# A change to a kernel

A Trainium2 kernel in Tile. Each change is traced through the code before it is run; then its result is given, and at the end why.

## The inputs

From the reference program:

~~~python
D_MODEL = 1024
BATCH = 1
SEQ = 256
DEPTH = 2
GRID_W = 64
CTX_LEN = 256
Q_BLOCK = 128
ROPE_THETA = 10000.0
EPS = 1e-6
SSM_EXPAND = 2
SSM_D_INNER = SSM_EXPAND * D_MODEL
SSM_HEAD_DIM = 64
SSM_HEADS = SSM_D_INNER // SSM_HEAD_DIM
SSM_GROUPS = 4
SSM_STATE = 128
SSM_CONV = 5
SSM_CHUNK = 128
SSM_BC = SSM_GROUPS * SSM_STATE
SSM_CONV_DIM = SSM_D_INNER + 2 * SSM_BC
GQA_HEAD_DIM = 128
GQA_HEADS = D_MODEL // GQA_HEAD_DIM
GQA_KV_HEADS = 2
GQA_GROUP = GQA_HEADS // GQA_KV_HEADS
GQA_WIDTH = GQA_HEADS * GQA_HEAD_DIM
GQA_KV_WIDTH = GQA_KV_HEADS * GQA_HEAD_DIM
DIFF_HEAD_DIM = 64
DIFF_HEADS = D_MODEL // (2 * DIFF_HEAD_DIM)
DIFF_QK_WIDTH = DIFF_HEADS * 2 * DIFF_HEAD_DIM
DIFF_V_WIDTH = DIFF_HEADS * 2 * DIFF_HEAD_DIM
N_BRANCHES = 3
FFN_HIDDEN = int(math.ceil(8 * D_MODEL / 3 / 256)) * 256
DEEPNORM_ALPHA = (2 * DEPTH) ** 0.25
DEEPNORM_BETA = (8 * DEPTH) ** -0.25
IN_WIDTH = sum(IN_SIZES)
IN_OFFSETS = tuple(int(o) for o in np.cumsum(IN_SIZES)[:-1])
~~~

The reference program's inputs, by name, type and shape:

~~~text
x: float32 [1, 256, 1024]
c: float32 [1, 1024]
ctx: float32 [1, 256, 1024]
c_ctx: float32 [1024]
ada_w: float32 [2, 1024, 6144]
ada_b: float32 [2, 6144]
w_in: float32 [2, 1024, 12864]
b_gate: float32 [2, 3072]
ssm_conv_w: float32 [2, 5, 3072]
ssm_conv_b: float32 [2, 3072]
ssm_dt_bias: float32 [2, 2, 32]
ssm_a_log: float32 [2, 2, 32]
ssm_d: float32 [2, 32]
ssm_norm_w: float32 [2, 2048]
w_ssm_out: float32 [2, 2048, 1024]
gqa_q_norm: float32 [2, 128]
gqa_k_norm: float32 [2, 128]
w_gqa_out: float32 [2, 1024, 1024]
diff_lambda: float32 [2, 4, 64]
diff_norm_w: float32 [2, 128]
w_diff_out: float32 [2, 1024, 1024]
w_o: float32 [2, 1024, 1024]
ln1_g: float32 [2, 1024]
ln1_b: float32 [2, 1024]
ffn_w_in: float32 [2, 1024, 5632]
ffn_w_out: float32 [2, 2816, 1024]
ln2_g: float32 [2, 1024]
ln2_b: float32 [2, 1024]
~~~

## The kernel

This version passes the check below. Parts that the changes do not touch are left out, as marked.

~~~python
import heapq
import math
import numpy as np
import concourse.bass as bass
import concourse.tile as tile
from concourse import mybir
F32 = mybir.dt.float32
F32R = mybir.dt.float32r
AF = mybir.ActivationFunctionType
ALU = mybir.AluOpType
AX = mybir.AxisListType
PSUM = bass.MemoryType.PSUM
DRAM = bass.MemoryType.DRAM
D = 1024
NT = 512
NL = 256
DEPTH = 2
KT = D // 128
GRID_W = 64
ROPE_THETA = 10000.0
EPS = 1e-6
HID = 2816
ALPHA = (2 * DEPTH) ** 0.25
O_Z, O_XS, O_B, O_C, O_DT = 0, 2048, 4096, 4608, 5120
O_GQ, O_GK, O_GV = 5184, 6208, 6464
O_DQ, O_DK, O_DV, O_GATE = 6720, 7744, 8768, 9792
C_ADAB, C_BG, C_CB, C_NW, C_G1, C_B1 = 0, 48, 72, 96, 112, 120
C_CW, C_G2, C_B2, C_DW, C_QN, C_KN, C_D = 128, 248, 256, 264, 265, 266, 267
NPAR = 283
NCONST = 6 * 128 + 4 * 256 + 2
FREE, TO_PE, TICK = 250, 270, 10240 / 3
HOP, SLACK = 250, 30000
CAP = {"raw": 6, "wh": 4, "wl": 4, "d": 4, "ada": 1, "row": 8, "yr": 3, "xa": 3, "re": 4}
RATIO = (1.4, 1.4)
SIZES = {"cst": 1, "w4": 14, "s2": 67, "misc": 4, "tiny": 40, "ps": 8}
def host_constants():
    def tables(head_dim):
        d_axis = head_dim // 2
        inv = ROPE_THETA ** (-np.arange(0, d_axis, 2, dtype=np.float32) / np.float32(d_axis))
        inv = inv.astype(np.float32)
        t = np.arange(NL)
        r = (t // GRID_W).astype(np.float32)[:, None] * inv
        c = (t % GRID_W).astype(np.float32)[:, None] * inv
        ang = np.concatenate([r, r, c, c], axis=-1)
        reps = 128 // head_dim
        return (np.tile(np.cos(ang).T, (reps, 1)).astype(np.float32),
                np.tile(np.sin(ang).T, (reps, 1)).astype(np.float32))
    def rotation(head_dim):
        q = head_dim // 4
        m = np.zeros((128, 128), np.float32)
        for b in range(0, 128, 2 * q):
            for i in range(q):
                m[b + q + i, b + i] = -1.0
                m[b + i, b + q + i] = 1.0
        return m
    cg, sg = tables(128)
    cd, sd = tables(64)
    up = np.triu(np.ones((128, 128), np.float32))
    sel = np.zeros((128, 2), np.float32)
    for g in range(4):
        for r in range(2):
            sel[32 * g + r, r] = 1.0
    parts = [np.eye(128, dtype=np.float32), up, np.ascontiguousarray(up.T), np.ones((128, 128), np.float32),
             rotation(128), rotation(64), cg, sg, cd, sd, sel]
    return np.ascontiguousarray(np.concatenate(parts, axis=1))
class View:
    __slots__ = ("buf", "ops", "shape", "box", "dims")
    def __init__(self, buf, ops, shape, box, dims):
        self.buf, self.ops, self.shape, self.box, self.dims = buf, ops, tuple(shape), box, dims
    def _with(self, op, shape, dims=None):
        return View(self.buf, self.ops + (op,), shape, self.box, dims)
    def __getitem__(self, key):
        if not isinstance(key, tuple):
            key = (key,)
        shape, dims, box = [], [], list(self.box)
        for n, k in enumerate(key):
            if isinstance(k, int):
                lo, hi = k, k + 1
            else:
                lo, hi, _ = k.indices(self.shape[n])
# ... lines 81 to 90 left out
    def rearrange(self, pattern, **sizes):
        lhs, rhs = pattern.split("->")
        def parse(t):
            out, group = [], None
            for w in t.replace("(", " ( ").replace(")", " ) ").split():
                if w == "(":
                    group = []
                elif w == ")":
                    out.append(group)
                    group = None
                elif group is not None:
                    group.append(w)
                else:
                    out.append([w])
            return out
        size = dict(sizes)
        for names, d in zip(parse(lhs), self.shape):
            known = math.prod(size[n] for n in names if n in size)
            for n in names:
                if n not in size:
                    size[n] = d // known
        return self._with(("rearrange", pattern, sizes), [math.prod(size[n] for n in g) for g in parse(rhs)])
    def unsqueeze(self, d):
        s = list(self.shape)
        s.insert(d, 1)
        return self._with(("unsqueeze", d), s)
    def to_broadcast(self, shape):
        return self._with(("to_broadcast", shape), shape)
    def bitcast(self, dt):
        return self._with(("bitcast", dt), self.shape, self.dims)
    def dt(self):
        return next((op[1] for op in reversed(self.ops) if op[0] == "bitcast"), self.buf.dt)
# ... lines 123 to 132 left out
class Buf:
    __slots__ = ("cls", "shape", "dt", "tag", "cap", "first", "last", "left", "writes", "reads", "ap", "held",
                 "seq", "groups", "units", "slot")
    def __init__(self, cls, shape, dt, tag, cap):
        self.cls, self.shape, self.dt, self.tag, self.cap = cls, shape, dt, tag, cap
        self.first = self.last = None
        self.left, self.held, self.ap = 0, False, None
        self.units, self.slot = 1, None
        if cls == "s2":
            n = math.prod(shape[1:])
            self.units = 4 if n > 256 else 2 if n > 128 else 1
        self.writes, self.reads, self.groups = [], [], []
def _overlap(a, b):
    return all(x0 < y1 and y0 < x1 for (x0, x1), (y0, y1) in zip(a, b))
def _covers(a, b):
    return all(x0 <= y0 and y1 <= x1 for (x0, x1), (y0, y1) in zip(a, b))
# ... lines 149 to 151 left out
class Plan:
    def __init__(self, sizes):
        self.sizes = sizes
        self.ops, self.bufs = [], []
        self.shift, self.open, self.spent = 0, None, {"PE": 0}
        self.vector, self.scalar = _Eng(self, "DVE", "vector"), _Eng(self, "Act", "scalar")
        self.tensor, self.gpsimd = _Eng(self, "PE", "tensor"), _Eng(self, "Pool", "gpsimd")
        self.sync = _Eng(self, "SP", "sync")
    def tile(self, cls, shape, dt, tag=None, cap=None):
        b = Buf(cls, list(shape), dt, tag, cap)
        b.seq = len(self.bufs)
        self.bufs.append(b)
        return View(b, (), shape, tuple((0, s) for s in shape), list(range(len(shape))))
    @staticmethod
    def free(v):
        return math.prod(v.shape[1:])
    def cost(self, eng, fn, out, ins, kw):
        n = self.free(out) if isinstance(out, View) else 0
        src = ins[0] if ins else None
# ... lines 171 to 196 left out
    def strips(self):
        return _Strips(self)
    def record(self, eng, fn, args, kw):
        outs, ins = [], []
        rest = list(args)
# ... lines 202 to 261 left out
    def schedule(self):
        ops = self.ops
        n = len(ops)
        for op in ops:
            op.succs = []
        for k, op in enumerate(ops):
            op.need = len(op.preds)
            op.ready = 0.0
            for j in op.preds:
                ops[j].succs.append(k)
        v, at = 0.0, []
        for op in ops:
            at.append(v)
            if op.eng == "PE":
                v += op.dur
        for k in range(n - 1, -1, -1):
            op = ops[k]
            hop = 2950 + op.nbytes / 360 if op.nbytes else op.dur + HOP
            last = at[k] if op.eng == "PE" else at[k] + SLACK
            op.prio = min([last] + [ops[j].prio - hop for j in op.succs])
        load = {c: np.zeros(n + 1, np.int32) for c in self.sizes}
        for b in self.bufs:
            if b.first is not None and b.cls in load:
                load[b.cls][b.first:b.last + 1] += b.units
        room = {c: 4 * s if c == "s2" else s for c, s in self.sizes.items()}
        for c, s in room.items():
            assert load[c].max() <= s, (c, int(load[c].max()), s, int(load[c].argmax()))
        used = {c: 0 for c in self.sizes}
        maps = [[0, 0, None] for _ in range(self.sizes["s2"])]
        count, fifo = {}, {}
        for b in self.bufs:
            if b.first is not None and b.cap:
                fifo.setdefault((b.cls, b.tag), []).append(b)
        for v in fifo.values():
# ... lines 296 to 308 left out
        cols, strip = {}, False
# ... lines 310 to 354 left out
        def fits(new):
            for c in set(b.cls for b in new):
                u = sum(b.units for b in new if b.cls == c)
                if used[c] + u > room[c] or (c == "s2" and u > 4 * sum(not bits for bits, _, _ in maps)):
                    return False
            return True
        def drop(b):
            used[b.cls] -= b.units
            load[b.cls][0:b.last + 1] -= b.units
            if b.cls == "s2":
                maps[b.slot[0]][0] &= ~(((1 << b.units) - 1) << b.slot[1])
            if b.cap:
                count[(b.cls, b.tag)] -= 1
        left = n
        while left:
            while wait and wait[0][0] <= t:
                k = heapq.heappop(wait)[1]
                heapq.heappush(ready[ops[k].eng], (ops[k].prio, k))
# ... lines 373 to 458 left out
        def real(v):
            if isinstance(v, View):
                if v.buf.ap is None:
                    v.buf.ap = make_tile(v.buf)
                return v.real()
            return v
        attr = {"PE": nc.tensor, "DVE": nc.vector, "Act": nc.scalar, "Pool": nc.gpsimd, "SP": nc.sync}
# ... lines 466 to 469 left out
class _Eng:
    def __init__(self, plan, eng, name):
        self._plan, self._eng = plan, eng
    def __getattr__(self, fn):
        return lambda *args, **kw: self._plan.record(self._eng, fn, args, kw)
class _Strips:
    def __init__(self, plan):
        self.plan = plan
    def __enter__(self):
        self.plan.open = Op()
        self.plan.open.calls = []
    def __exit__(self, *_):
        self.plan.open = None
def trunk(tc, x, c, cx, c_ctx, ada_w, ada_b, w_in, b_gate, conv_w, conv_b, dt_bias, a_log, ssm_d, norm_w,
          w_ssm_out, q_norm, k_norm, w_gqa_out, diff_lambda, diff_w, w_diff_out, w_o, ln1_g, ln1_b,
          ffn_w_in, ffn_w_out, ln2_g, ln2_b, consts, out):
    plan = Plan(SIZES)
    V, A, T, G, S = plan.vector, plan.scalar, plan.tensor, plan.gpsimd, plan.sync
    def t2(n=512, dt=F32, tag=None, cap=None):
        return plan.tile("s2", [128, n], dt, tag, cap)
    def t1(n=256, dt=F32, tag=None, cap=None):
        return plan.tile("s2", [128, n], dt, tag, cap)
    def th(n=128, tag=None, cap=None):
        return plan.tile("s2", [128, n], F32, tag, cap)
    def tiny(n, p=128):
        return plan.tile("tiny", [p, n], F32)
    def psum(tag=None, cap=None):
        return plan.tile("ps", [128, 512], F32, tag, cap)
    def psd():
        return psum("d", CAP["d"])
    def dram(shape):
        return plan.tile("dram", shape, F32)
    cst = plan.tile("cst", [128, NCONST], F32)
    S.dma_start(out=cst, in_=consts)
    ident, up, lo, ones, rotg, rotd = [cst[:, i * 128:(i + 1) * 128] for i in range(6)]
    cosg, sing, cosd, sind = [cst[:, 768 + i * 256:1024 + i * 256] for i in range(4)]
    sel = cst[:, 1792:1794]
    eps = tiny(1)
    V.memset(eps, EPS)
    def transpose(o, i):
        T.transpose(o, i, ident[:i.shape[0], :i.shape[0]])
    def load_raw(src, kt, cols):
        raw = plan.tile("w4", [128, kt, cols], F32, "raw", CAP["raw"])
        S.dma_start(out=raw, in_=src.rearrange("(k p) c -> p k c", p=128))
        return raw
    def load_w(src, kt, cols):
        raw = load_raw(src, kt, cols)
        wh = plan.tile("w4", [128, kt, cols], F32R, "wh", CAP["wh"])
        wl = plan.tile("w4", [128, kt, cols], F32R, "wl", CAP["wl"])
        A.copy(wh, raw)
        V.tensor_sub(wl, raw, wh.bitcast(F32))
        return wh, wl
    def dense(ps, w, kn, xs, first=True, last=True, c0=0, cols=128):
        wh, wl = w
        s = slice(c0, c0 + cols)
        for k in range(kn):
            xh, xl = xs(k)
            T.matmul(ps, wh[:, k, s], xh, start=first and k == 0, stop=False)
            T.matmul(ps, wh[:, k, s], xl, start=False, stop=False)
            T.matmul(ps, wl[:, k, s], xh, start=False, stop=last and k == kn - 1)
    def split(h, l, src):
        A.copy(h, src)
        V.tensor_sub(l, src, h.bitcast(F32))
    def sigmoid(o, src, bias=0.0):
        A.activation(o, src, AF.Exp, scale=-1.0, bias=bias)
        A.activation(o, o, AF.Ln, bias=1.0)
        A.activation(o, o, AF.Exp, scale=-1.0)
    def rsqrt(o, src, n):
        A.activation(o, src, AF.Ln, bias=eps, scale=1.0 / n)
        A.activation(o, o, AF.Exp, scale=-0.5)
    def mm3(ps, ah, al, bh, bl, start, stop):
        T.matmul(ps, ah, bh, start=start, stop=False)
        T.matmul(ps, ah, bl, start=False, stop=False)
        T.matmul(ps, al, bh, start=False, stop=stop)
    par, lam, nega, ada = {}, {}, {}, {}
    def cond_vectors():
        crow = th()
        S.dma_start(out=crow[0:8, :], in_=c.rearrange("o (k p) -> (o k) p", p=128))
        S.dma_start(out=crow[8:16, :], in_=c_ctx.rearrange("(k p) -> k p", p=128))
        ps = psum()
        transpose(ps[:, 0:16], crow[0:16, :])
        craw, csl = tiny(16), tiny(16)
        V.tensor_copy(craw, ps[:, 0:16])
        sigmoid(csl, craw)
        V.tensor_tensor(csl, csl, craw, ALU.mult)
        sc = t1().rearrange("p (k c) -> p k c", c=32)
        V.memset(sc, 0.0)
        for r in range(2):
            V.tensor_copy(sc[:, :, r:r + 1], csl[:, r * 8:r * 8 + 8].unsqueeze(2))
        return sc
    def load_params(i):
        rows = [th(), th(), th()]
        r2 = lambda a: a.rearrange("(k p) -> k p", p=128)
        for o, n, src in ((C_ADAB, 48, r2(ada_b[i])), (C_BG, 24, r2(b_gate[i])), (C_CB, 24, r2(conv_b[i])),
                          (C_NW, 16, r2(norm_w[i])), (C_G1, 8, r2(ln1_g[i])), (C_B1, 8, r2(ln1_b[i]))):
            G.dma_start(out=rows[0][o:o + n, :], in_=src)
        G.dma_start(out=rows[1][0:120, :], in_=conv_w[i].rearrange("k (j p) -> (k j) p", p=128))
        G.dma_start(out=rows[1][120:128, :], in_=r2(ln2_g[i]))
        G.dma_start(out=rows[2][0:8, :], in_=r2(ln2_b[i]))
        G.dma_start(out=rows[2][8:9, :], in_=diff_w[i:i + 1, :])
        G.dma_start(out=rows[2][9:10, :], in_=q_norm[i:i + 1, :])
        G.dma_start(out=rows[2][10:11, :], in_=k_norm[i:i + 1, :])
        dc = tiny(2, 16)
        G.dma_start(out=dc, in_=ssm_d[i].rearrange("(j h) -> j h", h=2))
        drow = th()[0:16, :]
        V.tensor_copy(drow.rearrange("j (h p) -> j h p", h=2), dc.unsqueeze(2).to_broadcast([16, 2, 64]))
        ps = psum()
        transpose(ps[:, 0:128], rows[0])
        transpose(ps[:, 128:256], rows[1])
        transpose(ps[:, 256:267], rows[2][0:11, :])
        transpose(ps[:, 267:283], drow)
        p = plan.tile("misc", [128, NPAR], F32)
        V.tensor_copy(p, ps[:, 0:NPAR])
        V.tensor_scalar(p[:, C_BG:C_CB], p[:, C_BG:C_CB], -1.0, None, ALU.mult)
        lam_init = 0.8 - 0.6 * math.exp(-0.3 * i)
        V.tensor_scalar(p[:, C_DW:C_DW + 1], p[:, C_DW:C_DW + 1], 1.0 - lam_init, None, ALU.mult)
        par[i] = p
        na = tiny(2, 64)
        G.dma_start(out=na[:, 0:1], in_=a_log[i].rearrange("t h -> (t h)").unsqueeze(1))
        G.dma_start(out=na[:, 1:2], in_=dt_bias[i].rearrange("t h -> (t h)").unsqueeze(1))
        A.activation(na[:, 0:1], na[:, 0:1], AF.Exp)
        nega[i] = na
        dl = t1()[0:1, :].rearrange("o (a b) -> o a b", b=64)
        G.dma_start(out=dl, in_=diff_lambda[i:i + 1])
        pr = th()[0:1, :].rearrange("o (a b) -> o a b", b=64)
        sm = tiny(4, 1)
        for j in range(2):
            V.tensor_tensor(pr[:, j, :], dl[:, 2 * j, :], dl[:, 2 * j + 1, :], ALU.mult)
        V.tensor_reduce(sm[:, 0:2], pr, AX.X, ALU.add)
        A.activation(sm[:, 0:2], sm[:, 0:2], AF.Exp)
        V.tensor_sub(sm[:, 2:3], sm[:, 1:2], sm[:, 0:1])
        V.tensor_scalar(sm[:, 2:3], sm[:, 2:3], -lam_init, None, ALU.add)
        psl = psum()
        T.matmul(psl[:, 0:1], ones[0:1, :], sm[:, 2:3], start=True, stop=True)
        nl = tiny(1)
        V.tensor_copy(nl, psl[:, 0:1])
        lam[i] = nl
    def make_ada(i, cc):
        if i not in ada:
            ada[i] = plan.tile("misc", [128, 48, 2], F32)
        ps = psum("ada", CAP["ada"])
        ws = []
        for u in range(4):
            ws.append(load_raw(ada_w[i][u * 256:(u + 1) * 256, cc * 512:(cc + 1) * 512], 2, 512))
            if u % 2 == 1:
                with plan.strips():
                    for g in range(4):
                        k = 2 * u - 2 + g
                        T.matmul(ps[32 * g:32 * g + 32, :], scT[:, k, :], ws[k // 2][:, k % 2, :],
                                 start=(u == 1), stop=(u == 3), tile_position=(0, 32 * g))
        ev = t2()
        A.copy(ev, ps)
        psT = psum()
        for q in range(4):
            transpose(psT[:, q * 128:(q + 1) * 128], ev[:, q * 128:(q + 1) * 128])
        tot = tiny(8).rearrange("p (b r) -> p b r", r=2)
        V.tensor_reduce(tot, psT.rearrange("p (b g r) -> p b r g", g=4, r=32)[:, :, 0:2, :], AX.X, ALU.add)
        b0 = 4 * cc
        bias = par[i][:, C_ADAB + b0:C_ADAB + b0 + 4].unsqueeze(2).to_broadcast([128, 4, 2])
        V.tensor_tensor(ada[i][:, b0:b0 + 4, :], tot, bias, ALU.add)
    def mod_cols(i, m, gb):
        t = plan.tile("tiny", [128, 2, 2, KT], F32)
        for r in range(2):
            sc = ada[i][:, (m + 1) * 8:(m + 2) * 8, r]
            sh = ada[i][:, m * 8:(m + 1) * 8, r]
            V.tensor_scalar(t[:, 0, r, :], sc, 1.0, None, ALU.add)
            if gb is None:
                V.tensor_copy(t[:, 1, r, :], sh)
            else:
                g0, b0, p = gb
                V.tensor_tensor(t[:, 1, r, :], t[:, 0, r, :], p[:, b0:b0 + 8], ALU.mult)
                V.tensor_tensor(t[:, 1, r, :], t[:, 1, r, :], sh, ALU.add)
                V.tensor_tensor(t[:, 0, r, :], t[:, 0, r, :], p[:, g0:g0 + 8], ALU.mult)
        return t
    def alpha_cols(i, g0, b0):
        t = plan.tile("tiny", [128, 2, KT], F32)
        V.tensor_scalar(t[:, 0, :], par[i][:, g0:g0 + 8], ALPHA, None, ALU.mult)
        V.tensor_scalar(t[:, 1, :], par[i][:, b0:b0 + 8], ALPHA, None, ALU.mult)
        return t
    scT = cond_vectors()
    load_params(0)
    for cc in range(4):
        make_ada(0, cc)
    mc0 = mod_cols(0, 0, None)
    xa_d = dram([KT, 128, NT])
    xT = [(t2(NT, F32R), t2(NT, F32R)) for _ in range(KT)]
    for t in range(4):
        r = 1 if t < 2 else 0
        src = (cx if t < 2 else x)[0, (t % 2) * 128:(t % 2) * 128 + 128, :]
        ts_ = slice(t * 128, (t + 1) * 128)
        for q in range(2):
            xt = t2()
            S.dma_start(out=xt, in_=src[:, q * 512:(q + 1) * 512])
            ps = psum()
            for j in range(4):
                transpose(ps[:, j * 128:(j + 1) * 128], xt[:, j * 128:(j + 1) * 128])
            xa = t2()
            A.mul(xa, ps, ALPHA)
            G.dma_start(out=xa_d[4 * q:4 * q + 4, :, ts_].rearrange("k p c -> p k c"),
                        in_=xa.rearrange("p (k c) -> p k c", c=128))
            for j in range(4):
                d = 4 * q + j
                v = th()
                V.tensor_scalar(v, ps[:, j * 128:(j + 1) * 128], mc0[:, 0, r, d:d + 1], mc0[:, 1, r, d:d + 1],
                                ALU.mult, ALU.add)
                split(xT[d][0][:, ts_], xT[d][1][:, ts_], v)
    for i in range(DEPTH):
        need_ctx = i < DEPTH - 1
        T0 = 0 if need_ctx else NL
        TN = NT - T0
        P, W = par[i], w_in[i]
        segs = [(0, 1), (256, 0)] if need_ctx else [(256, 0)]
        groups = ([(0, 256)] if need_ctx else []) + [(256, 512)]
        y_d = dram([32, 128, NT])
        f_d = dram([64, NT])
        def xcols(a, b):
            return lambda k: (xT[k][0][:, a:b], xT[k][1][:, a:b])
        def proj(col, a, cols=128, halves=False):
            w = load_w(W[:, col:col + cols], KT, cols)
            ps = psd()
            if halves and a == 0:
                dense(ps[0:cols, 0:256], w, KT, xcols(0, 256), cols=cols)
                dense(ps[0:cols, 256:512], w, KT, xcols(256, 512), cols=cols)
            else:
                dense(ps[0:cols, 0:NT - a], w, KT, xcols(a, NT), cols=cols)
            return ps
        h8 = lambda a: a.rearrange("p (h d) -> p h d", d=64)
        h4 = lambda a: a.rearrange("p (h t) -> p h t", t=128)
        fl = lambda a: a.rearrange("p c h -> p (c h)")
        tok = lambda: plan.tile("s2", [128, 4, 64], F32)
        adt_tok, dt_tok, f_tok, nf_tok, wdec, etot = [tok() for _ in range(6)]
        def do_dt():
            ps = proj(O_DT, 0, cols=64, halves=True)
            xx, e, z, pl = [t2()[0:64] for _ in range(4)]
            V.tensor_scalar(xx, ps[0:64], nega[i][:, 1:2], None, ALU.add)
            A.activation(e, xx, AF.Abs)
            A.activation(e, e, AF.Exp, scale=-1.0)
            V.tensor_scalar(xx, xx, 0.0, None, ALU.max)
            V.tensor_scalar(z, e, 2.0, None, ALU.add)
            V.reciprocal(z, z)
            V.tensor_tensor(z, z, e, ALU.mult)
            V.tensor_tensor(e, z, z, ALU.mult)
            V.tensor_scalar(pl, e, 1.0 / 17, None, ALU.mult)
            for k in (15, 13, 11, 9, 7, 5, 3):
                V.scalar_tensor_tensor(pl, pl, 1.0 / k, e, ALU.add, ALU.mult)
            V.scalar_tensor_tensor(pl, pl, 1.0, z, ALU.add, ALU.mult)
            V.scalar_tensor_tensor(xx, pl, 2.0, xx, ALU.mult, ALU.add)
            V.tensor_scalar(pl, xx, nega[i][:, 0:1], -1.0, ALU.mult, ALU.mult)
            ps2 = psum()
            for cc in range(4):
                transpose(ps2[:, cc * 64:cc * 64 + 64], pl[:, cc * 128:(cc + 1) * 128])
                transpose(ps2[:, 256 + cc * 64:320 + cc * 64], xx[:, cc * 128:(cc + 1) * 128])
            V.tensor_copy(fl(adt_tok), ps2[:, 0:256])
            A.copy(fl(dt_tok), ps2[:, 256:512])
            ps3 = psum()
            for cc in range(4):
                s = slice(cc * 128, (cc + 1) * 128)
                with plan.strips():
                    T.matmul(ps3[0:32, s], adt_tok[:, cc, 0:32], up, start=True, stop=True)
                    T.matmul(ps3[32:64, s], adt_tok[:, cc, 32:64], lo, start=True, stop=True, tile_position=(0, 32))
            fT = t2()[0:64]
            V.tensor_copy(fT, ps3[0:64])
            G.dma_start(out=f_d, in_=fT)
            ps4 = psum()
            for cc in range(4):
                transpose(ps4[:, cc * 64:cc * 64 + 64], fT[:, cc * 128:(cc + 1) * 128])
            T.matmul(ps4[:, 256:512], ones, fl(adt_tok), start=True, stop=True)
            V.tensor_copy(fl(f_tok), ps4[:, 0:256])
            V.tensor_scalar(nf_tok, f_tok, -1.0, None, ALU.mult)
            A.activation(fl(etot), ps4[:, 256:512], AF.Exp)
            V.tensor_tensor(fl(wdec), ps4[:, 256:512], fl(f_tok), ALU.subtract)
            A.activation(fl(wdec), fl(wdec), AF.Exp)
            V.tensor_tensor(fl(wdec), fl(wdec), fl(dt_tok), ALU.mult)
        def conv(col, j, dst, a, halves=False):
            n = NT - a
            ps = proj(col, a, halves=halves)
            p3 = ps[:, 0:n].rearrange("p (s t) -> p s t", t=256)
            acc = t2(n)
            a3 = acc.rearrange("p (s t) -> p s t", t=256)
            wc = lambda k: P[:, C_CW + k * 24 + j:C_CW + k * 24 + j + 1]
            A.activation(acc, ps[:, 0:n], AF.Identity, scale=wc(2), bias=P[:, C_CB + j:C_CB + j + 1])
            for k in (0, 1, 3, 4):
                o = k - 2
                lo_, hi_ = max(0, -o), 256 - max(0, o)
                V.scalar_tensor_tensor(a3[:, :, lo_:hi_], p3[:, :, lo_ + o:hi_ + o], wc(k), a3[:, :, lo_:hi_],
                                       ALU.mult, ALU.add)
            sg = t2(n)
            sigmoid(sg, acc)
            V.tensor_tensor(dst[:, a:NT], sg, acc, ALU.mult)
        def ssm_steps():
            do_dt()
            yield
            for g in range(4):
                Bg, Cg = t2(), t2()
                conv(O_B + g * 128, 16 + g, Bg, 0, halves=(g == 0))
                yield
                conv(O_C + g * 128, 20 + g, Cg, T0, halves=(g == 0))
                yield
                xs = []
                for b in range(4):
                    xs.append(t2())
                    conv(O_XS + (g * 4 + b) * 128, g * 4 + b, xs[b], 0)
                    yield
                x_tok = {}
                for cc in range(4):
                    ps = psum()
                    for b in range(4):
                        transpose(ps[:, b * 128:(b + 1) * 128], xs[b][:, cc * 128:cc * 128 + 128])
                    x_tok[cc] = t2()
                    A.copy(x_tok[cc], ps)
                ps = psum()
                bts = t2()
# ... lines 782 to 888 left out
        sc_d, sc_g = 64 ** -0.5, 128 ** -0.5
        def rope(dst_h, dst_l, src, cos, sin, rot, evict):
            t = src
            if evict:
# ... lines 893 to 900 left out
            split(dst_h, dst_l, o)
        def values(col):
            ws = [load_w(W[k0 * 128:(k0 + 4) * 128, col:col + 256], 4, 256) for k0 in (0, 4)]
            out = []
# ... lines 905 to 917 left out
        def pt_tiles(nk):
            return [[t2(512, F32R) for _ in range(nk // 256)] for _ in range(2)]
        def to_keys(p, pt, nk, half):
            ps = psum()
            for kt in range(nk // 128):
# ... lines 923 to 1028 left out
        def ada_steps():
            if i == 0:
                for cc in range(4, 12):
                    make_ada(0, cc)
                    yield
        acc_d, t_d = dram([KT, 128, TN]), dram([KT, 128, TN])
        def load_y(y0):
# ... lines 1036 to 1042 left out
            return y
        def reload(src, d):
            t = t2(TN, tag="re", cap=CAP["re"])
            S.dma_start(out=t, in_=src[d])
            return t
        def merge_steps(b, y0, w_src, first):
            y = load_y(y0)
            yield
# ... lines 1051 to 1065 left out
        def spent():
            return plan.spent["PE"]
        def advance(gen, cost):
            s0 = spent()
            while spent() - s0 < cost:
                if next(gen, gen) is gen:
                    break
            return cost - (spent() - s0)
        def side():
            yield from gqa_steps()
            yield from merge_steps(1, 24, w_gqa_out, True)
            yield from diff_steps()
            yield from merge_steps(2, 16, w_diff_out, False)
            yield from merge_steps(0, 0, w_ssm_out, False)
# ... lines 1080 to 1088 left out
        for _ in rest:
            pass
        for _ in adas:
            pass
        y = load_y(8)
        mm = []
        for d in range(KT):
            w = load_w(w_ssm_out[i][D:2 * D, d * 128:(d + 1) * 128], KT, 128)
            ps = psd()
            dense(ps[:, 0:TN], w, KT, lambda k: y[k])
            t, o = reload(t_d, d), reload(acc_d, d)
            V.tensor_tensor(t, t, ps[:, 0:TN], ALU.mult)
            V.tensor_tensor(o, o, t, ALU.add)
            mh, ml = t2(TN, F32R), t2(TN, F32R)
            split(mh, ml, o)
            mm.append((mh, ml))
        def layer_norm(rt, t0):
            s = slice(t0 - T0, t0 - T0 + 256)
            acc = t1()
            V.tensor_tensor(acc, rt[0][:, s], rt[1][:, s], ALU.add)
            for d in range(2, KT):
                V.tensor_tensor(acc, acc, rt[d][:, s], ALU.add)
            psm, psv = psum(), psum()
            T.matmul(psm[:, 0:256], ones, acc, start=True, stop=True)
            for d0 in (0, 4):
                sqs = []
                for d in range(d0, d0 + 4):
                    V.scalar_tensor_tensor(rt[d][:, s], psm[:, 0:256], -1.0 / D, rt[d][:, s], ALU.mult, ALU.add)
                    sqs.append(t1())
                    A.activation(sqs[-1], rt[d][:, s], AF.Square)
                with plan.strips():
                    for g in range(4):
                        T.matmul(psv[32 * g:32 * g + 32, 0:256], ones[:, 0:32], sqs[g],
                                 start=(d0 == 0), stop=(d0 == 4), tile_position=(0, 32 * g))
            part = t1()
            A.copy(part, psv[:, 0:256])
            pst = psum()
            T.matmul(pst[:, 0:256], ones, part, start=True, stop=True)
            rs = t1()
            rsqrt(rs, pst[:, 0:256], 32 * D)
            return rs
        def resid(rt, d, ps, xa, gm, first):
            for (t0, r) in segs:
                s = slice(t0 - T0, t0 - T0 + 256)
                V.scalar_tensor_tensor(rt[d][:, s], ps[:, s], ada[i][:, gm * 8 + d, r:r + 1],
                                       xa[:, s] if first else rt[d][:, s], ALU.mult, ALU.add)
        def load_xa(src, d):
            xa = t2(TN, tag="xa", cap=CAP["xa"])
            S.dma_start(out=xa, in_=src[d, :, T0:])
            return xa
        def next_stream(rt, rs, t0, r, d, mc, ac, xn, x0, xd):
            s = slice(t0 - T0, t0 - T0 + 256)
            o = slice(t0 - x0, t0 - x0 + 256)
            v = t1()
            V.scalar_tensor_tensor(v, rt[d][:, s], mc[:, 0, r, d:d + 1], rs, ALU.mult, ALU.mult)
            A.activation(xn[d][0][:, o], v, AF.Identity, bias=mc[:, 1, r, d:d + 1])
            V.scalar_tensor_tensor(xn[d][1][:, o], v, mc[:, 1, r, d:d + 1], xn[d][0][:, o].bitcast(F32),
                                   ALU.add, ALU.subtract)
        def next_resid(rt, rs, t0, d, ac, xd):
            s = slice(t0 - T0, t0 - T0 + 256)
            xo = t1()
            V.tensor_tensor(xo, rt[d][:, s], rs, ALU.mult)
            A.activation(xo, xo, AF.Identity, scale=ac[:, 0, d:d + 1], bias=ac[:, 1, d:d + 1])
            G.dma_start(out=xd[d, :, t0:t0 + 256], in_=xo)
        def norm_stage(rt, mc, ac, x0):
            xd = dram([KT, 128, NT])
            xn = [(t2(NT - x0, F32R), t2(NT - x0, F32R)) for _ in range(KT)]
            rss = []
            for (t0, r) in segs:
                rs = layer_norm(rt, t0)
                rss.append(rs)
                for d in range(KT):
                    next_stream(rt, rs, t0, r, d, mc, ac, xn, x0, xd)
            for (t0, r), rs in zip(segs, rss):
                for d in range(KT):
                    next_resid(rt, rs, t0, d, ac, xd)
            return xn, xd
        mc1 = mod_cols(i, 3, (C_G1, C_B1, P))
        ac1 = alpha_cols(i, C_G1, C_B1)
        rt = [t2(TN) for _ in range(KT)]
        for d in range(KT):
            xa = load_xa(xa_d, d)
            w = load_w(w_o[i][:, d * 128:(d + 1) * 128], KT, 128)
            ps = psd()
            dense(ps[:, 0:TN], w, KT, lambda k: mm[k])
            resid(rt, d, ps, xa, 2, True)
        hT, xd1 = norm_stage(rt, mc1, ac1, T0)
        rt2 = [t2(TN) for _ in range(KT)]
        if need_ctx:
            load_params(i + 1)
        nada = 0
        for j0, j1 in ((0, 8), (8, 16), (16, 22)):
            hid = []
            for j in range(j0, j1):
                pab = []
                for o in (0, HID):
                    w = load_w(ffn_w_in[i][:, o + j * 128:o + (j + 1) * 128], KT, 128)
                    ps = psd()
                    if need_ctx and j == 0:
                        for h in range(2):
                            hs = slice(h * 256, h * 256 + 256)
                            dense(ps[:, hs], w, KT, lambda k: (hT[k][0][:, hs], hT[k][1][:, hs]))
                    else:
                        dense(ps[:, 0:TN], w, KT, lambda k: hT[k])
                    pab.append(ps[:, 0:TN])
                sg = t2(TN)
                sigmoid(sg, pab[0])
                V.tensor_tensor(sg, sg, pab[0], ALU.mult)
                V.tensor_tensor(sg, sg, pab[1], ALU.mult)
                hh, hl = t2(TN, F32R), t2(TN, F32R)
                split(hh, hl, sg)
                hid.append((hh, hl))
                if need_ctx and j % 2 == 1 and nada < 12:
                    make_ada(i + 1, nada)
                    nada += 1
            for d in range(KT):
                xa = load_xa(xd1, d) if j0 == 0 else None
                w = load_w(ffn_w_out[i][j0 * 128:j1 * 128, d * 128:(d + 1) * 128], j1 - j0, 128)
                ps = psd()
                dense(ps[:, 0:TN], w, j1 - j0, lambda k: hid[k])
                resid(rt2, d, ps, xa, 5, j0 == 0)
        if need_ctx:
            while nada < 12:
                make_ada(i + 1, nada)
                nada += 1
            mc2 = mod_cols(i + 1, 0, (C_G2, C_B2, P))
            ac2 = alpha_cols(i, C_G2, C_B2)
            xT, xa_d = norm_stage(rt2, mc2, ac2, 0)
        else:
            rs = layer_norm(rt2, 256)
            for d in range(KT):
                V.tensor_tensor(rt2[d], rt2[d], rs, ALU.mult)
                V.tensor_scalar(rt2[d], rt2[d], P[:, C_G2 + d:C_G2 + d + 1], P[:, C_B2 + d:C_B2 + d + 1],
                                ALU.mult, ALU.add)
            for q in range(2):
                for t in range(2):
                    ps = psum()
                    for j in range(4):
                        transpose(ps[:, j * 128:(j + 1) * 128], rt2[4 * q + j][:, t * 128:(t + 1) * 128])
                    ot = t2()
                    A.copy(ot, ps)
                    S.dma_start(out=out[0, t * 128:(t + 1) * 128, q * 512:(q + 1) * 512], in_=ot)
    order = plan.schedule()
    nc = tc.nc
    pools, stack = {}, []
    for cls, n in SIZES.items():
        p = tc.tile_pool(name=cls, bufs=n, space=PSUM) if cls == "ps" else tc.tile_pool(name=cls, bufs=n)
        pools[cls] = p.__enter__()
        stack.append(p)
    dp = tc.tile_pool(name="dram", bufs=1, space=DRAM)
# ... lines 1239 to 1241 left out
    def make_tile(b):
        if b.cls == "dram":
            return pools["dram"].tile(b.shape, b.dt, name=f"dram{b.seq}")
        if b.units == 4 or b.cls != "s2":
            return pools[b.cls].tile(b.shape, b.dt, name=f"{b.cls}_{b.seq}", tag=b.cls)
        m, o, gen = b.slot
        if (m, gen) not in shared:
            shared[m, gen] = pools["s2"].tile([128, 512], b.dt, name=f"shared{m}_{gen}", tag="s2")
# ... lines 1250 to 1260 left out
_INS = ['x', 'c', 'ctx', 'c_ctx', 'ada_w', 'ada_b', 'w_in', 'b_gate', 'ssm_conv_w', 'ssm_conv_b',
# ... lines 1262 to 1264 left out
_OUT = ((1, 256, 1024), 'float32')
def kernel(**inputs):
# ... lines 1267 to 1273 left out
    for name, a in host.items():
        a = _np.ascontiguousarray(a)
        arrays[f"in_{name}_dram"] = a
        args.append(nc.dram_tensor(f"in_{name}_dram", a.shape, mybir.dt.from_np(a.dtype), kind="ExternalInput").ap())
    dt = mybir.dt.from_np(_np.dtype(_OUT[1]))
    args.append(nc.dram_tensor("out_0_dram", _OUT[0], dt, kind="ExternalOutput").ap())
# ... lines 1280 to 1284 left out
~~~

## The check

Each version is built for the chip and then run in the instruction-level simulator with its race detector on. The run must end, and the outputs must be finite and agree with the reference within bounds. A version can fail by a data race, a semaphore race, a deadlock, NaN or inf, wrong values, a read of memory that it has not written, or a refusal by the build. The simulator fills memory that was never written with NaN and refuses most reads of bytes that still belong to an earlier tile. Tile gives a tile its slot at its first write; tiles of one tag take their slots in the order in which the code first writes them, while other ready work may be reordered; a deadlock over slots is found when the kernel is built.

## Change 1, to the kernel above

~~~diff
--- before.py
+++ after.py
@@ -27,12 +27,13 @@
 C_ADAB, C_BG, C_CB, C_NW, C_G1, C_B1 = 0, 48, 72, 96, 112, 120
 C_CW, C_G2, C_B2, C_DW, C_QN, C_KN, C_D = 128, 248, 256, 264, 265, 266, 267
 NPAR = 283
-NCONST = 6 * 128 + 4 * 256 + 2
+NCONST = 5 * 128 + 4 * 256
 FREE, TO_PE, TICK = 250, 270, 10240 / 3
-HOP, SLACK = 250, 30000
+HOP, SLACK = 250, 10000
 CAP = {"raw": 6, "wh": 4, "wl": 4, "d": 4, "ada": 1, "row": 8, "yr": 3, "xa": 3, "re": 4}
 RATIO = (1.4, 1.4)
-SIZES = {"cst": 1, "w4": 14, "s2": 67, "misc": 4, "tiny": 40, "ps": 8}
+HALVES, HALVES_FF = 6, 2
+SIZES = {"cst": 1, "id": 1, "w4": 14, "s2": 67, "misc": 4, "tiny": 40, "ps": 8}
 def host_constants():
     def tables(head_dim):
         d_axis = head_dim // 2
@@ -56,12 +57,8 @@
     cg, sg = tables(128)
     cd, sd = tables(64)
     up = np.triu(np.ones((128, 128), np.float32))
-    sel = np.zeros((128, 2), np.float32)
-    for g in range(4):
-        for r in range(2):
-            sel[32 * g + r, r] = 1.0
     parts = [np.eye(128, dtype=np.float32), up, np.ascontiguousarray(up.T), np.ones((128, 128), np.float32),
-             rotation(128), rotation(64), cg, sg, cd, sd, sel]
+             rotation(128), rotation(64), cg, sg, cd, sd]
     return np.ascontiguousarray(np.concatenate(parts, axis=1))
 class View:
     __slots__ = ("buf", "ops", "shape", "box", "dims")
@@ -277,8 +274,10 @@
         for k in range(n - 1, -1, -1):
             op = ops[k]
             hop = 2950 + op.nbytes / 360 if op.nbytes else op.dur + HOP
-            last = at[k] if op.eng == "PE" else at[k] + SLACK
-            op.prio = min([last] + [ops[j].prio - hop for j in op.succs])
+            if op.eng == "PE":
+                op.prio = at[k]
+            else:
+                op.prio = max(min([at[k] + SLACK] + [ops[j].prio - hop for j in op.succs]), at[k])
         load = {c: np.zeros(n + 1, np.int32) for c in self.sizes}
         for b in self.bufs:
             if b.first is not None and b.cls in load:
@@ -500,10 +499,10 @@
     def dram(shape):
         return plan.tile("dram", shape, F32)
     cst = plan.tile("cst", [128, NCONST], F32)
-    S.dma_start(out=cst, in_=consts)
-    ident, up, lo, ones, rotg, rotd = [cst[:, i * 128:(i + 1) * 128] for i in range(6)]
-    cosg, sing, cosd, sind = [cst[:, 768 + i * 256:1024 + i * 256] for i in range(4)]
-    sel = cst[:, 1792:1794]
+    ident = plan.tile("id", [128, 128], F32)
+    S.dma_start(out=ident, in_=consts[:, 0:128])
+    up, lo, ones, rotg, rotd = [cst[:, i * 128:(i + 1) * 128] for i in range(5)]
+    cosg, sing, cosd, sind = [cst[:, 640 + i * 256:896 + i * 256] for i in range(4)]
     eps = tiny(1)
     V.memset(eps, EPS)
     def transpose(o, i):
@@ -526,7 +525,8 @@
             xh, xl = xs(k)
             T.matmul(ps, wh[:, k, s], xh, start=first and k == 0, stop=False)
             T.matmul(ps, wh[:, k, s], xl, start=False, stop=False)
-            T.matmul(ps, wl[:, k, s], xh, start=False, stop=last and k == kn - 1)
+        for k in range(kn):
+            T.matmul(ps, wl[:, k, s], xs(k)[0], start=False, stop=last and k == kn - 1)
     def split(h, l, src):
         A.copy(h, src)
         V.tensor_sub(l, src, h.bitcast(F32))
@@ -584,11 +584,13 @@
         lam_init = 0.8 - 0.6 * math.exp(-0.3 * i)
         V.tensor_scalar(p[:, C_DW:C_DW + 1], p[:, C_DW:C_DW + 1], 1.0 - lam_init, None, ALU.mult)
         par[i] = p
+    def load_scalars(i):
         na = tiny(2, 64)
         G.dma_start(out=na[:, 0:1], in_=a_log[i].rearrange("t h -> (t h)").unsqueeze(1))
         G.dma_start(out=na[:, 1:2], in_=dt_bias[i].rearrange("t h -> (t h)").unsqueeze(1))
         A.activation(na[:, 0:1], na[:, 0:1], AF.Exp)
         nega[i] = na
+        lam_init = 0.8 - 0.6 * math.exp(-0.3 * i)
         dl = t1()[0:1, :].rearrange("o (a b) -> o a b", b=64)
         G.dma_start(out=dl, in_=diff_lambda[i:i + 1])
         pr = th()[0:1, :].rearrange("o (a b) -> o a b", b=64)
@@ -648,31 +650,50 @@
         return t
     scT = cond_vectors()
     load_params(0)
-    for cc in range(4):
-        make_ada(0, cc)
-    mc0 = mod_cols(0, 0, None)
+    make_ada(0, 0)
+    make_ada(0, 2)
+    xrow = {}
+    for q in range(2):
+        for t in range(4):
+            src = (cx if t < 2 else x)[0, (t % 2) * 128:(t % 2) * 128 + 128, :]
+            xrow[q, t] = t2()
+            S.dma_start(out=xrow[q, t], in_=src[:, q * 512:(q + 1) * 512])
+        if q == 0:
+            make_ada(0, 1)
+            make_ada(0, 3)
+    S.dma_start(out=cst, in_=consts[:, 128:])
+    load_scalars(0)
     xa_d = dram([KT, 128, NT])
     xT = [(t2(NT, F32R), t2(NT, F32R)) for _ in range(KT)]
-    for t in range(4):
-        r = 1 if t < 2 else 0
-        src = (cx if t < 2 else x)[0, (t % 2) * 128:(t % 2) * 128 + 128, :]
-        ts_ = slice(t * 128, (t + 1) * 128)
-        for q in range(2):
-            xt = t2()
-            S.dma_start(out=xt, in_=src[:, q * 512:(q + 1) * 512])
-            ps = psum()
-            for j in range(4):
-                transpose(ps[:, j * 128:(j + 1) * 128], xt[:, j * 128:(j + 1) * 128])
-            xa = t2()
-            A.mul(xa, ps, ALPHA)
-            G.dma_start(out=xa_d[4 * q:4 * q + 4, :, ts_].rearrange("k p c -> p k c"),
-                        in_=xa.rearrange("p (k c) -> p k c", c=128))
-            for j in range(4):
-                d = 4 * q + j
-                v = th()
-                V.tensor_scalar(v, ps[:, j * 128:(j + 1) * 128], mc0[:, 0, r, d:d + 1], mc0[:, 1, r, d:d + 1],
-                                ALU.mult, ALU.add)
-                split(xT[d][0][:, ts_], xT[d][1][:, ts_], v)
+    xraw = {}
+    for q in range(2):
+        for m in (4 * q, 4 * q + 2):
+            for t0 in (0, 2):
+                ps = psum()
+                for e in range(2):
+                    for t in range(2):
+                        transpose(ps[:, e * 256 + t * 128:e * 256 + t * 128 + 128],
+                                  xrow[q, t0 + t][:, (m % 4 + e) * 128:(m % 4 + e + 1) * 128])
+                xraw[m, t0] = t2()
+                A.copy(xraw[m, t0], ps)
+    for q in range(2):
+        one = tiny(8).rearrange("p (b r) -> p b r", r=2)
+        V.tensor_scalar(one, ada[0][:, 8 + 4 * q:12 + 4 * q, :], 1.0, None, ALU.add)
+        for t0, r in ((0, 1), (2, 0)):
+            ts_ = slice(t0 * 128, t0 * 128 + 256)
+            for m in (4 * q, 4 * q + 2):
+                for d in (m, m + 1):
+                    v = t1()
+                    A.activation(v, xraw[m, t0][:, (d - m) * 256:(d - m) * 256 + 256], AF.Identity,
+                                 scale=one[:, d - 4 * q, r:r + 1], bias=ada[0][:, d, r:r + 1])
+                    h = xT[d][0][:, ts_]
+                    V.tensor_copy(h, v)
+                    V.tensor_sub(xT[d][1][:, ts_], v, h.bitcast(F32))
+    for (m, t0), xr in xraw.items():
+        xa = t2()
+        A.mul(xa, xr, ALPHA)
+        S.dma_start(out=xa_d[m:m + 2, :, t0 * 128:t0 * 128 + 256].rearrange("k p c -> p k c"),
+                    in_=xa.rearrange("p (k c) -> p k c", c=256))
     for i in range(DEPTH):
         need_ctx = i < DEPTH - 1
         T0 = 0 if need_ctx else NL
@@ -684,10 +705,12 @@
         f_d = dram([64, NT])
         def xcols(a, b):
             return lambda k: (xT[k][0][:, a:b], xT[k][1][:, a:b])
-        def proj(col, a, cols=128, halves=False):
+        half = [HALVES]
+        def proj(col, a, cols=128):
             w = load_w(W[:, col:col + cols], KT, cols)
             ps = psd()
-            if halves and a == 0:
+            half[0] -= 1
+            if half[0] >= 0 and a == 0:
                 dense(ps[0:cols, 0:256], w, KT, xcols(0, 256), cols=cols)
                 dense(ps[0:cols, 256:512], w, KT, xcols(256, 512), cols=cols)
             else:
@@ -699,7 +722,7 @@
         tok = lambda: plan.tile("s2", [128, 4, 64], F32)
         adt_tok, dt_tok, f_tok, nf_tok, wdec, etot = [tok() for _ in range(6)]
         def do_dt():
-            ps = proj(O_DT, 0, cols=64, halves=True)
+            ps = proj(O_DT, 0, cols=64)
             xx, e, z, pl = [t2()[0:64] for _ in range(4)]
             V.tensor_scalar(xx, ps[0:64], nega[i][:, 1:2], None, ALU.add)
             A.activation(e, xx, AF.Abs)
@@ -740,9 +763,9 @@
             V.tensor_tensor(fl(wdec), ps4[:, 256:512], fl(f_tok), ALU.subtract)
             A.activation(fl(wdec), fl(wdec), AF.Exp)
             V.tensor_tensor(fl(wdec), fl(wdec), fl(dt_tok), ALU.mult)
-        def conv(col, j, dst, a, halves=False):
+        def conv(col, j, dst, a):
             n = NT - a
-            ps = proj(col, a, halves=halves)
+            ps = proj(col, a)
             p3 = ps[:, 0:n].rearrange("p (s t) -> p s t", t=256)
             acc = t2(n)
             a3 = acc.rearrange("p (s t) -> p s t", t=256)
@@ -761,9 +784,9 @@
             yield
             for g in range(4):
                 Bg, Cg = t2(), t2()
-                conv(O_B + g * 128, 16 + g, Bg, 0, halves=(g == 0))
+                conv(O_B + g * 128, 16 + g, Bg, 0)
                 yield
-                conv(O_C + g * 128, 20 + g, Cg, T0, halves=(g == 0))
+                conv(O_C + g * 128, 20 + g, Cg, T0)
                 yield
                 xs = []
                 for b in range(4):
@@ -1103,19 +1126,18 @@
             split(mh, ml, o)
             mm.append((mh, ml))
         def layer_norm(rt, t0):
-            s = slice(t0 - T0, t0 - T0 + 256)
             acc = t1()
-            V.tensor_tensor(acc, rt[0][:, s], rt[1][:, s], ALU.add)
+            V.tensor_tensor(acc, rt[0, t0], rt[1, t0], ALU.add)
             for d in range(2, KT):
-                V.tensor_tensor(acc, acc, rt[d][:, s], ALU.add)
+                V.tensor_tensor(acc, acc, rt[d, t0], ALU.add)
             psm, psv = psum(), psum()
             T.matmul(psm[:, 0:256], ones, acc, start=True, stop=True)
             for d0 in (0, 4):
                 sqs = []
                 for d in range(d0, d0 + 4):
-                    V.scalar_tensor_tensor(rt[d][:, s], psm[:, 0:256], -1.0 / D, rt[d][:, s], ALU.mult, ALU.add)
+                    V.scalar_tensor_tensor(rt[d, t0], psm[:, 0:256], -1.0 / D, rt[d, t0], ALU.mult, ALU.add)
                     sqs.append(t1())
-                    A.activation(sqs[-1], rt[d][:, s], AF.Square)
+                    A.activation(sqs[-1], rt[d, t0], AF.Square)
                 with plan.strips():
                     for g in range(4):
                         T.matmul(psv[32 * g:32 * g + 32, 0:256], ones[:, 0:32], sqs[g],
@@ -1127,29 +1149,24 @@
             rs = t1()
             rsqrt(rs, pst[:, 0:256], 32 * D)
             return rs
-        def resid(rt, d, ps, xa, gm, first):
-            for (t0, r) in segs:
-                s = slice(t0 - T0, t0 - T0 + 256)
-                V.scalar_tensor_tensor(rt[d][:, s], ps[:, s], ada[i][:, gm * 8 + d, r:r + 1],
-                                       xa[:, s] if first else rt[d][:, s], ALU.mult, ALU.add)
-        def load_xa(src, d):
-            xa = t2(TN, tag="xa", cap=CAP["xa"])
-            S.dma_start(out=xa, in_=src[d, :, T0:])
+        def resid(o, d, ps, prev, gm, r):
+            V.scalar_tensor_tensor(o, ps, ada[i][:, gm * 8 + d, r:r + 1], prev, ALU.mult, ALU.add)
+        def load_xa(src, d, t0):
+            xa = t1(tag="xa", cap=CAP["xa"])
+            S.dma_start(out=xa, in_=src[d, :, t0:t0 + 256])
             return xa
         def next_stream(rt, rs, t0, r, d, mc, ac, xn, x0, xd):
-            s = slice(t0 - T0, t0 - T0 + 256)
             o = slice(t0 - x0, t0 - x0 + 256)
             v = t1()
-            V.scalar_tensor_tensor(v, rt[d][:, s], mc[:, 0, r, d:d + 1], rs, ALU.mult, ALU.mult)
+            V.scalar_tensor_tensor(v, rt[d, t0], mc[:, 0, r, d:d + 1], rs, ALU.mult, ALU.mult)
             A.activation(xn[d][0][:, o], v, AF.Identity, bias=mc[:, 1, r, d:d + 1])
             V.scalar_tensor_tensor(xn[d][1][:, o], v, mc[:, 1, r, d:d + 1], xn[d][0][:, o].bitcast(F32),
                                    ALU.add, ALU.subtract)
         def next_resid(rt, rs, t0, d, ac, xd):
-            s = slice(t0 - T0, t0 - T0 + 256)
             xo = t1()
-            V.tensor_tensor(xo, rt[d][:, s], rs, ALU.mult)
+            V.tensor_tensor(xo, rt[d, t0], rs, ALU.mult)
             A.activation(xo, xo, AF.Identity, scale=ac[:, 0, d:d + 1], bias=ac[:, 1, d:d + 1])
-            G.dma_start(out=xd[d, :, t0:t0 + 256], in_=xo)
+            S.dma_start(out=xd[d, :, t0:t0 + 256], in_=xo)
         def norm_stage(rt, mc, ac, x0):
             xd = dram([KT, 128, NT])
             xn = [(t2(NT - x0, F32R), t2(NT - x0, F32R)) for _ in range(KT)]
@@ -1165,17 +1182,19 @@
             return xn, xd
         mc1 = mod_cols(i, 3, (C_G1, C_B1, P))
         ac1 = alpha_cols(i, C_G1, C_B1)
-        rt = [t2(TN) for _ in range(KT)]
-        for d in range(KT):
-            xa = load_xa(xa_d, d)
-            w = load_w(w_o[i][:, d * 128:(d + 1) * 128], KT, 128)
-            ps = psd()
-            dense(ps[:, 0:TN], w, KT, lambda k: mm[k])
-            resid(rt, d, ps, xa, 2, True)
+        rt = {(d, t0): t1() for t0, _ in segs for d in range(KT)}
+        for t0, r in segs:
+            for d in range(KT):
+                xa = load_xa(xa_d, d, t0)
+                w = load_w(w_o[i][:, d * 128:(d + 1) * 128], KT, 128)
+                ps = psd()
+                dense(ps[:, 0:256], w, KT, lambda k: tuple(a[:, t0 - T0:t0 - T0 + 256] for a in mm[k]))
+                resid(rt[d, t0], d, ps[:, 0:256], xa, 2, r)
         hT, xd1 = norm_stage(rt, mc1, ac1, T0)
-        rt2 = [t2(TN) for _ in range(KT)]
+        rt2 = {(d, t0): t1() for t0, _ in segs for d in range(KT)}
         if need_ctx:
             load_params(i + 1)
+            load_scalars(i + 1)
         nada = 0
         for j0, j1 in ((0, 8), (8, 16), (16, 22)):
             hid = []
@@ -1184,7 +1203,7 @@
                 for o in (0, HID):
                     w = load_w(ffn_w_in[i][:, o + j * 128:o + (j + 1) * 128], KT, 128)
                     ps = psd()
-                    if need_ctx and j == 0:
+                    if need_ctx and j < HALVES_FF:
                         for h in range(2):
                             hs = slice(h * 256, h * 256 + 256)
                             dense(ps[:, hs], w, KT, lambda k: (hT[k][0][:, hs], hT[k][1][:, hs]))
@@ -1201,12 +1220,16 @@
                 if need_ctx and j % 2 == 1 and nada < 12:
                     make_ada(i + 1, nada)
                     nada += 1
-            for d in range(KT):
-                xa = load_xa(xd1, d) if j0 == 0 else None
-                w = load_w(ffn_w_out[i][j0 * 128:j1 * 128, d * 128:(d + 1) * 128], j1 - j0, 128)
-                ps = psd()
-                dense(ps[:, 0:TN], w, j1 - j0, lambda k: hid[k])
-                resid(rt2, d, ps, xa, 5, j0 == 0)
+            passes = [[s] for s in segs] if j1 == 22 else [segs]
+            for part in passes:
+                for d in range(KT):
+                    w = load_w(ffn_w_out[i][j0 * 128:j1 * 128, d * 128:(d + 1) * 128], j1 - j0, 128)
+                    ps = psd()
+                    a, z = part[0][0] - T0, part[-1][0] - T0 + 256
+                    dense(ps[:, a:z], w, j1 - j0, lambda k: tuple(o[:, a:z] for o in hid[k]))
+                    for t0, r in part:
+                        prev = load_xa(xd1, d, t0) if j0 == 0 else rt2[d, t0]
+                        resid(rt2[d, t0], d, ps[:, t0 - T0:t0 - T0 + 256], prev, 5, r)
         if need_ctx:
             while nada < 12:
                 make_ada(i + 1, nada)
@@ -1217,14 +1240,14 @@
         else:
             rs = layer_norm(rt2, 256)
             for d in range(KT):
-                V.tensor_tensor(rt2[d], rt2[d], rs, ALU.mult)
-                V.tensor_scalar(rt2[d], rt2[d], P[:, C_G2 + d:C_G2 + d + 1], P[:, C_B2 + d:C_B2 + d + 1],
-                                ALU.mult, ALU.add)
+                o = rt2[d, 256]
+                V.tensor_tensor(o, o, rs, ALU.mult)
+                V.tensor_scalar(o, o, P[:, C_G2 + d:C_G2 + d + 1], P[:, C_B2 + d:C_B2 + d + 1], ALU.mult, ALU.add)
             for q in range(2):
                 for t in range(2):
                     ps = psum()
                     for j in range(4):
-                        transpose(ps[:, j * 128:(j + 1) * 128], rt2[4 * q + j][:, t * 128:(t + 1) * 128])
+                        transpose(ps[:, j * 128:(j + 1) * 128], rt2[4 * q + j, 256][:, t * 128:(t + 1) * 128])
                     ot = t2()
                     A.copy(ot, ps)
                     S.dma_start(out=out[0, t * 128:(t + 1) * 128, q * 512:(q + 1) * 512], in_=ot)
~~~

### Trace

1. Diff hunks in order.
 - `NCONST` becomes 5*128+4*256, `SLACK` 10000, and `HALVES`, `HALVES_FF` and class `"id"` are added.
 - `sel` leaves the host constants.
 - `schedule`: new `op.prio`.
 - `cst` splits into `ident` (tag `id`) and a smaller `cst`.
 - `dense`: the `wl` matmuls move into a second loop.
 - `load_params` splits into itself and `load_scalars`.
 - Prologue: `xrow`, `xraw`, `one`, `xa_d` and `xT`, with reordered `make_ada`.
 - `proj`/`conv`: a counter `half` replaces the `halves` argument.
 - `layer_norm`, `resid`, `load_xa`, `next_*`: `rt` is keyed `(d, t0)`, tiles of 256 columns; `xd` stores go on SP.
 - w_o loop: per segment.
 - FFN: two halves for j < 2, and `passes` in the down projection.
 - Final output: keys `(d, 256)`.

2. Constants. The host array is 6*128+4*256 = 1792 columns. `consts[:, 0:128]` is the identity and `consts[:, 128:]` has 1664 columns = 640+1024 = `NCONST`. Inside `cst`, `up` is 0:128, `lo` 128:256, `ones` 256:384, `rotg` 384:512, `rotd` 512:640; the cosine tables start at 640, the last being 1408:1664. All match `parts`. Bytes per partition: 1794*4 = 7176 before, 6656+512 = 7168 now, so SBUF does not grow. No printed line reads `sel`: `make_ada` sums by `V.tensor_reduce`.

3. Is `cst` read before its DMA is recorded? `cond_vectors`, `load_params(0)` and the four `make_ada` calls use `transpose`, thus `ident`, whose DMA stands before `eps`. The only early reader of `ones` was the `psl` matmul, now in `load_scalars(0)`, directly after `S.dma_start(out=cst, in_=consts[:, 128:])`. `lam_init` is recomputed there. Layer 1 calls both functions. No stale name or early read.

4. `dense`. First trip k=0: the wh·xh matmul has start; wh·xl follows. At k=7 neither stops. The second loop runs wl·xh for k=0..7 and the stop falls at k=7. The same 24 products accumulate, in another order. With cols=64, `c0` is 0 and `s` is 0:64 as before.

5. Two groups share one bank in the halves form. Could the second group's start come before the first group's late `wl` matmuls? The Trainium skill's PSUM page says a start clears the bits of the whole bank on the written quadrants, so a first group resumed later would overwrite. In recorded order the first group stops before the second starts, and TensorE matmuls complete in program order. What remains is the plan's own reordering: PE priority is now `at[k]`, the cumulative PE time in recorded order, but a later ready op could be chosen while an earlier one lacks operands. `Buf` has a `groups` list, which points to bank groups being tracked in `record`, but those lines are left out. The earlier version already exposed this same pattern: with `halves`, its first group also waited on `wl` within the group while the second group used the same bank. The printed lines show no failure; this remains a residual risk.

6. Prologue loads. For q=0, t=0..3 and then q=1, `xrow[q, t]` takes columns q*512. At m=0, t0=0: e=0,t=0 writes ps 0:128 from row columns 0:128; e=1,t=1 writes 384:512 from `xrow[0,1]` columns 128:256. At the last trip, m=6, t0=2: m%4=2, e=1 reads columns 384:512 of `xrow[1,3]`. Thus `xraw[m,t0]` holds feature block m in columns 0:256 and m+1 in 256:512. The reader takes `(d - m) * 256`, which matches.

7. Modulation. `one` is `ada[0][:, 8+4q:12+4q]` plus 1: q=0 needs blocks 0:4 (cc 0) and 8:12 (cc 2); q=1 needs 4:8 (cc 1) and 12:16 (cc 3). All four were made. For d=7, index d-4q = 3, within 4. Segment t0=0 uses r=1, the context, as the old `r = 1 if t < 2`. Activation computes func(scale*in+bias), so v = x*(1+scale)+shift. A per-partition scale view was already used in `conv`'s `scale=wc(2)`. `V.tensor_copy(h, v)` writes F32R on VectorE, an engine that already writes F32R in `split`. Every `xT[d]` column 0:512 is covered for both halves.

8. `xa_d`. `xa` is `xraw` times ALPHA, viewed as (k=2, c=256), stored to blocks m:m+2, tokens t0*128 to +256. Eight stores cover 8 blocks by 512 tokens. Does the move from the Pool queue to SP lose an order against `load_xa`? The skill's DMA page says one queue does not order two DMAs; the wait must come from tracked dependencies, and `xa_d` is still a tracked DRAM tile in both forms, since Tile generates the semaphores. `xd` stores behave alike.

9. Segment keys. Layer 0: `segs` = (0,1),(256,0), T0=0, so 16 tiles of 2 units, 32 units, equal to the old 8 of 4. Layer 1: T0=256, only key 256; `mm[k]` slice is 0:256. `layer_norm(rt2, 256)` and the final transposes use key `(d, 256)` with 256 columns. `next_resid` in layer 1 writes `xd[d, :, 256:512]`, exactly what `load_xa(xd1, d, 256)` reads.

10. FFN down projection. Chunks (0,8) and (8,16): part = `segs`, a=0, z=512 in layer 0; z=256 in layer 1. Chunk (16,22): a:z = 0:256, then 256:512, each into a fresh `psd` with `resid` reading the same columns. The first chunk's `prev` comes from `load_xa`, so `rt2` is written before chunk two reads it in place. One PSUM input per VectorE op. The lambdas over `a`, `z` and `hs` run inside the call, so late binding does no harm.

11. `proj` counter: six calls per layer; a call with a≠0 takes the single form. Two halves of 256 compute the same as one 512. Printed callers no longer pass `halves`; calls in left-out lines are not guessed at.

12. Slots. In the prologue, `xrow` 32 units, `xT` 64 and `xraw` 32 total 128, well below 268 with temporaries. During FFN: `hT` 64, `hid` 64, `rt2` 32, again well below. Even if each of 16 `rt2` tiles occupied its own map, 16+16+16 maps leave 19. `xa` shrinks to 2 units in layer 0 under the same cap. The lower bound `at[k]` keeps non-PE work near recorded order. `allowed`, `place` and `take` are left out; nothing printed forms a cycle.

13. Weighing: indices, operands and first writes all close. The riskiest new access is the larger use of two accumulation groups in one bank with `wl` deferred, closed in recorded order by `stop=last and k == kn - 1` before the second start, and resting on bank-group tracking. Second is the scheduler's new priority. The forecast is a pass.

Verdict before the run: it passes the check (chance of passing: 83 in 100).

### Result

The version passed the check.

## Why change 1 passed

A near version read memory that it had not written, or went out of bounds:

~~~text
RuntimeError: Attempt to read data for sbuf tensor cst_0_334 (id: 65) accessed memory that's uninitialized
~~~

From that version to this one:

~~~diff
--- before.py
+++ after.py
@@ -585,4 +585,5 @@
         V.tensor_scalar(p[:, C_DW:C_DW + 1], p[:, C_DW:C_DW + 1], 1.0 - lam_init, None, ALU.mult)
         par[i] = p
+    def load_scalars(i):
         na = tiny(2, 64)
         G.dma_start(out=na[:, 0:1], in_=a_log[i].rearrange("t h -> (t h)").unsqueeze(1))
@@ -590,4 +591,5 @@
         A.activation(na[:, 0:1], na[:, 0:1], AF.Exp)
         nega[i] = na
+        lam_init = 0.8 - 0.6 * math.exp(-0.3 * i)
         dl = t1()[0:1, :].rearrange("o (a b) -> o a b", b=64)
         G.dma_start(out=dl, in_=diff_lambda[i:i + 1])
@@ -661,4 +663,5 @@
             make_ada(0, 3)
     S.dma_start(out=cst, in_=consts[:, 128:])
+    load_scalars(0)
     xa_d = dram([KT, 128, NT])
     xT = [(t2(NT, F32R), t2(NT, F32R)) for _ in range(KT)]
@@ -1192,4 +1195,5 @@
         if need_ctx:
             load_params(i + 1)
+            load_scalars(i + 1)
         nada = 0
         for j0, j1 in ((0, 8), (8, 16), (16, 22)):
~~~

The place that the near version breaks is the split of the constants. `ident` is loaded at once by `S.dma_start(out=ident, in_=consts[:, 0:128])`, but `cst`, which holds `ones`, is now filled only after the `xrow` loads. In the near version `load_params(0)` ran before that DMA was recorded and still held `T.matmul(psl[:, 0:1], ones[0:1, :], sm[:, 2:3], start=True, stop=True)`. No earlier write of `cst` existed for that read to depend on.

The message names `cst_0_334`, which fits `name=f"{b.cls}_{b.seq}"` for class `cst`, number 0: the tile made first. It does not name the reader; by the printed code it is the `psl` matmul, the only read of `cst` recorded ahead of its load, and the lines that differ move that read behind the load.

This version opens `def load_scalars(i):` ahead of that part and calls `load_scalars(0)` right after `S.dma_start(out=cst, in_=consts[:, 128:])`, so the write is recorded first. Of the constants, what stays in `load_params(0)` uses only `ident`. The kernel before the change was protected by one DMA that filled all of `cst` ahead of every reader.

The deciding rule, that a matmul's read of an SBUF tile needs an earlier recorded write of its bytes, comes from the code's order and the message. What the near version would give on a chip is not run.

The trace in hindsight. The forecast was right. Step 3 decided it: it asked whether `cst` is read before its DMA is recorded, found `ones` in the `psl` matmul as the only early reader, and closed it with `load_scalars(0)` after the load. Step 13 ranked the paired accumulation groups as riskiest and did not list this read, though step 3 had closed it. Steps 5 and 12 rested on left-out lines: the tracking of `groups` in `record`, and `allowed`, `place` and `take`. The pass settles both doubts for this check: no group was cleared early with a visible wrong value, and no slot deadlock arose.

To carry over. When one constant load is split and part of it is moved later, list every reader of the late part, inside helper functions too, and check that each is recorded after that part's DMA.
